# Two-layer hybrid trunk: attention, FFT mixing, pooling and state-space branches

A Trainium2 kernel in Tile, and a series of changes to it. Each change is traced through the code, then its result is given.

Each of the two layers normalizes a 1024-channel, 1040-position hidden state in three column chunks and feeds four branches: attention, FFT mixing, pooling and a state-space scan over ten blocks of 104 positions. Matrix products run on TensorE into PSUM banks, mostly as three products of high and low float32r parts, while VectorE and ScalarE evacuate them and, together with GpSimd, split and scale. Python generators emit the work, and `weave` interleaves several of them by step counts, so a `yield` fixes where one stream's instructions stand against another's. Most large operands share 32 SBUF slots of tag "big", and intermediate results are parked in DRAM tiles. The framework tracks every tile access in the emitted order and creates the semaphores, so a read sees the writes that were emitted before it.

## The inputs

The reference program's inputs, by name, type and shape:

~~~text
x: float32 [1, 1024, 1024]
meta_tokens: float32 [16, 1024]
norm_w: float32 [2, 1024]
w_in: float32 [2, 1024, 4880]
w_out: float32 [2, 2048, 1024]
pool_w: float32 [2, 4, 128, 128]
pool_scale: float32 [2, 512]
fourier_w: float32 [2, 512, 512]
conv_w: float32 [2, 4, 1024]
conv_b: float32 [2, 1024]
dt_bias: float32 [2, 2, 8]
a_log: float32 [2, 2, 8]
d_skip: float32 [2, 8]
ssd_norm_w: float32 [2, 512]
q_norm_w: float32 [2, 64]
k_norm_w: float32 [2, 64]
~~~

## The kernel

This version passes the check below. Parts that the changes do not touch are left out, as marked.

~~~python
from contextlib import ExitStack
from itertools import islice
import numpy as np
import concourse.bass as bass
import concourse.tile as tile
from concourse import mybir
from concourse._compat import with_exitstack
F32 = mybir.dt.float32
F32R = mybir.dt.float32r
AF = mybir.ActivationFunctionType
ALU = mybir.AluOpType
AX = mybir.AxisListType
PSUM = bass.MemoryType.PSUM
DRAM = bass.MemoryType.DRAM
D = 1024
SEQ = 1024
NM = 16
L = NM + SEQ
DEPTH = 2
EPS = 1e-6
CH = [(0, 348), (348, 346), (694, 346)]
SLOT = 1056
QC = 104
NQ = L // QC
KT = 9
HALF = L // 2
KCH = [(0, 262), (262, 260)]
WINDOWS = (2, 4, 8, 16)
T_UP, T_GP, T_FA, T_FB, T_GF, T_XBC, T_Z, T_Q, T_K, T_V, T_GA = 0, 4, 8, 10, 12, 16, 24, 28, 32, 33, 34
NT = 38
V_NW, V_PS, V_CW, V_CB, V_SN, V_DS, V_QN, V_KN, V_DTB, V_AL = 0, 8, 12, 44, 52, 56, 60, 61, 62, 63
NV = 64
C_ID, C_BLK, C_MF, C_MB, C_RC, C_RC_END = 0, 128, 256, 360, 464, 464 + 96
NC = C_RC_END
MARKS = []
@with_exitstack
def hybrid_trunk(ctx: ExitStack, tc: tile.TileContext, io, out, depth=DEPTH, taps=None):
    nc = tc.nc
    taps = taps or {}
    def tap(name, ap, idx=None):
        if name in taps:
            nc.sync.dma_start(taps[name] if idx is None else taps[name][idx], ap)
    const = ctx.enter_context(tc.tile_pool(name="const", bufs=1))
    bigp = ctx.enter_context(tc.tile_pool(name="bigp", bufs=1))
    wp = ctx.enter_context(tc.tile_pool(name="wp", bufs=2))
    smp = ctx.enter_context(tc.tile_pool(name="smp", bufs=2))
    psp = ctx.enter_context(tc.tile_pool(name="psp", bufs=2, space=PSUM))
    drp = ctx.enter_context(tc.tile_pool(name="drp", bufs=1, space=DRAM))
    ct = const.tile([128, NC], F32, name="ct")
    nc.sync.dma_start(ct, io["consts"])
    vecs = const.tile([128, DEPTH * NV], F32, name="vecs")
    nc.sync.dma_start(vecs, io["vecs"])
    ident = ct[:, C_ID:C_ID + 128]
    blk = ct[:, C_BLK:C_BLK + 128]
    ones = const.tile([128, 128], F32, name="ones")
    nc.vector.memset(ones, 1.0)
    epst = const.tile([128, 1], F32, name="epst")
    nc.vector.memset(epst, EPS)
    FW, TW = 17, 20
    NBIG, NBB = 32, 5
    WB = (4, 5)
    PB, LAG = 4, 2
    GK = 2
    FB = (8, 7, 0, 2, 3, 2, 9, 11)
    GA = (50, 50, 50, 20)
    PS, WF = 50, 1.3
    FN = (10, 17, 17, 17, 27)
    PC = 8 // GK
    uid = [0]
    def nm(s):
        uid[0] += 1
        return f"{s}{uid[0]}"
    def big(dt=F32):
        return bigp.tile([128, SLOT], dt, name=nm("big"), tag="big", bufs=NBIG)
    SMB = {"n": 6, "s": 4}
    def sm(tag="n", dt=F32):
        pool = phase["p"] if tag == "q" else smp
        return pool.tile([128, 348], dt, name=nm("sm" + tag), tag="sm" + tag, bufs=phase["q"] if tag == "q" else SMB[tag])
    phase = {}
    def chunk_tile(tag, dt=F32):
        return phase["p"].tile([128, 348], dt, name=nm(tag), tag=tag, bufs=PB)
    def bb():
        return phase["p"].tile([128, 8 * QC], F32, name=nm("bb"), tag="bb", bufs=NBB)
    PSB = {"mm": 2, "sc": 3, "pv": 1, "xx": 2}
    def ps(tag):
        return psp.tile([128, 512], F32, name=nm("ps" + tag), tag=tag, bufs=PSB[tag])
    def f(ap):
        return ap.bitcast(F32)
    def split(hi, lo, src):
        nc.scalar.copy(hi, src)
        nc.vector.tensor_tensor(lo, src, f(hi), op=ALU.subtract)
    def mm3(out_ps, ah, al, bh, bl, start, stop):
        nc.tensor.matmul(out_ps, ah, bh, start=start, stop=False)
        nc.tensor.matmul(out_ps, ah, bl, start=False, stop=False)
        nc.tensor.matmul(out_ps, al, bh, start=False, stop=stop)
    def rstd(ssum, cw, n, tag="n"):
        lt = sm(tag)
        nc.scalar.activation(lt[:, :cw], ssum, AF.Ln, bias=epst, scale=1.0 / n)
        y = sm(tag)
        nc.scalar.activation(y[:, :cw], lt[:, :cw], AF.Exp, scale=-0.5)
        u = sm(tag)
        nc.scalar.activation(u[:, :cw], y[:, :cw], AF.Square)
        nc.vector.scalar_tensor_tensor(u[:, :cw], ssum, n * EPS, u[:, :cw], op0=ALU.add, op1=ALU.mult)
        nc.vector.tensor_scalar(u[:, :cw], u[:, :cw], -0.5 / n, 1.5, op0=ALU.mult, op1=ALU.add)
        nc.vector.tensor_tensor(y[:, :cw], y[:, :cw], u[:, :cw], op=ALU.mult)
        return y
    class S:
        pass
    def vec(l, col, n=1):
        return vecs[:, l * NV + col:l * NV + col + n]
    def prenorm(l, src):
        h = [big() for _ in range(8)]
        hh = [big(F32R) for _ in range(8)]
        hl = [big(F32R) for _ in range(8)]
        for ci, (c0, cw) in enumerate(CH):
            for d in range(8):
                nc.sync.dma_start(h[d][:, c0:c0 + cw], src(d, ci))
        for c0, cw in CH:
            acc = [chunk_tile("pl"), chunk_tile("pl")]
            for d in range(4):
                for i, eng in ((0, nc.gpsimd), (1, nc.vector)):
                    sq = acc[i] if d == 0 else chunk_tile("pf")
                    nc.scalar.activation(sq[:, :cw], h[4 * i + d][:, c0:c0 + cw], AF.Square)
                    if d:
                        eng.tensor_tensor(acc[i][:, :cw], acc[i][:, :cw], sq[:, :cw], op=ALU.add)
            ss = ps("xx")
            for i in range(2):
                nc.tensor.matmul(ss[:, :cw], ones, acc[i][:, :cw], start=(i == 0), stop=(i == 1))
            rs = rstd(ss[:, :cw], cw, D)
            for d in range(8):
                t = sm()
                hi, lo = hh[d][:, c0:c0 + cw], hl[d][:, c0:c0 + cw]
                nc.vector.scalar_tensor_tensor(t[:, :cw], h[d][:, c0:c0 + cw], vec(l, V_NW + d), rs[:, :cw], op0=ALU.mult, op1=ALU.mult)
                nc.scalar.copy(hi, t[:, :cw])
                (nc.vector if d % 2 else nc.gpsimd).tensor_tensor(lo, t[:, :cw], f(hi), op=ALU.subtract)
        return hh, hl
    def wsplit(raws, cols=128):
        r = []
        for raw in raws:
            wh = wp.tile([128, 4, 128], F32R, name=nm("wh"), tag="wh", bufs=WB[1])
            wl = wp.tile([128, 4, 128], F32R, name=nm("wl"), tag="wl", bufs=WB[1])
            split(wh[:, :, :cols], wl[:, :, :cols], raw)
            r += [(wh[:, k, :cols], wl[:, k, :cols]) for k in range(4)]
        return r
    def wraw(src, cols=128):
        w = wp.tile([128, 4, 128], F32, name=nm("wr"), tag="wr", bufs=WB[0])
        nc.sync.dma_start(w[:, :, :cols], src)
        return w[:, :, :cols]
    def proj(s, w, evac, cols=128):
        for ci, (c0, cw) in enumerate(CH):
            p = ps("mm")
            for k in range(8):
                mm3(p[:cols, :cw], *w[k], s.hh[k][:, c0:c0 + cw], s.hl[k][:, c0:c0 + cw], k == 0, k == 7)
                if k % GK == GK - 1 and k < 7:
                    yield
            evac(ci, c0, cw, p[:cols, :cw])
            yield
    def win(l, t):
        return wsplit([wraw(io["w1"][l, t, :, 4 * i:4 * i + 4]) for i in range(2)])
    def proj_copy(s, w, off=0):
        t = big()
        yield from proj(s, w, lambda ci, c0, cw, p: nc.scalar.copy(t[:, off + c0:off + c0 + cw], p))
        return t
    def keep_raw(s, key, i, w, n, cols=128):
        if key not in s.gd:
            s.gd[key] = drp.tile([n, cols, L], F32, name=nm("gd"))
        def evac(ci, c0, cw, p):
            t = sm("s")
            nc.scalar.copy(t[:cols, :cw], p)
            nc.sync.dma_start(s.gd[key][i, :, c0:c0 + cw], t[:cols, :cw])
        yield from proj(s, w, evac, cols)
    def spill(l, s, t0, n, key):
        for i in range(n):
            yield from keep_raw(s, key, i, win(l, t0 + i), n)
    def spill_dt(l, s):
        yield from keep_raw(s, "dt", 0, wsplit([wraw(io["wdt"][l, :, k:k + 4], 40) for k in (0, 4)], 40), 1, 40)
    def fft_proj(l, s):
        for i in range(2):
            c = 1 - i
            for kind in range(2):
                ws = []
                for k in (0, 4):
                    a = wraw(io["w1"][l, T_FA + i, :, k:k + 4])
                    b = wraw(io["w1"][l, T_FB + i, :, k:k + 4])
                    r = (a, b)[kind]
                    nc.vector.tensor_tensor(r[:, :, c:], a[:, :, c:], b[:, :, c:], op=(ALU.add, ALU.subtract)[kind])
                    ws += wsplit([r])
                u = yield from proj_copy(s, ws)
                def fold(o, u, op):
                    nc.vector.tensor_tensor(o[:, 1:HALF], u[:, 1:HALF], u[:, HALF + 1:L][:, ::-1], op=op)
                if i == 0 and kind == 1:
                    y = big()[0:1, 0:HALF + 1]
                    nc.vector.tensor_copy(y, u[0:1, 0:HALF + 1])
                    fold(y, u[0:1], ALU.add)
                    nc.sync.dma_start(s.md["ny"], y)
                if kind == 1:
                    nc.vector.memset(u[:, 0:1], 0.0)
                fold(u, u, (ALU.add, ALU.subtract)[kind])
                n = HALF + 1 - kind
                nc.sync.dma_start(s.md["r"][2 * i + kind, :, :n], u[:, :n])
                yield
    def silu_(aps):
        for ap in aps:
            nc.scalar.activation(ap, ap, AF.Silu)
        tc.keep_in_program_order(nc.scalar.preload_act_table_set("natural_log_exp_and_others"))
    def gates(src, n0, n):
        g = [big() for _ in range(n)]
        for i in range(n):
            nc.sync.dma_start(g[i][:, :L], src[n0 + i])
        silu_([t[:, :L] for t in g])
        return g
    def parts(o):
        hi, lo = big(F32R), big(F32R)
        split(hi[:, :L], lo[:, :L], o)
        return hi, lo
    def load_mixed(s, key):
        m = [[big(F32R) for _ in range(4)] for _ in range(2)]
        for c0, cw in CH:
            for k in range(4):
                t = sm("s")
                nc.sync.dma_start(t[:, :cw], s.md[key][k, :, c0:c0 + cw])
                split(m[0][k][:, c0:c0 + cw], m[1][k][:, c0:c0 + cw], t[:, :cw])
        return m
    def outproj(l, g, mixed, src, dst, chunks=(0, 1, 2), off=0, pool=False):
        mh, ml = mixed()
        for d in range(8):
            w = wsplit([wraw(io["w2"][l, g, d])])
            for ci in chunks:
                c0, cw = CH[ci]
                ht = sm("s")[:, :cw]
                nc.sync.dma_start(ht, src(d, ci))
                p = ps("mm")
                for k in range(4):
                    mm3(p[:, :cw], *w[k], mh[k][:, c0:c0 + cw], ml[k][:, c0:c0 + cw], k == 0, k == 3)
                if pool:
                    t = sm("s")[:, :cw]
                    nc.scalar.copy(t, p[:, :cw])
                    nc.gpsimd.tensor_tensor(ht, ht, t, op=ALU.add)
                else:
                    nc.vector.tensor_tensor(ht, ht, p[:, :cw], op=ALU.add)
                skip = max(off - c0, 0)
                nc.sync.dma_start(dst(d, ci), ht[:, skip:])
                yield
    def pool_group(l, s, g):
# ... lines 245 to 285 left out
        yield
    def fft_tables(l, s):
        cc = big()
        nc.sync.dma_start(cc[:, :1026], io["cc"])
        t = [big() for _ in range(4)]
        cN = t[2][0:1, 512:512 + 257]
        nc.sync.dma_start(cN, io["cn"])
        a = [t[i][:, 0:512] for i in range(4)]
        nc.vector.memset(t[2][0:1, 0:512], 0.0)
        wn = t[3][0:1, 512:1024]
        nc.sync.dma_start(a[0], io["fw"][l, 0])
        nc.sync.dma_start(a[1], io["fw"][l, 1])
        nc.sync.dma_start(t[2][1:128, 0:512], io["fw"][l, 2, 1:128])
        nc.sync.dma_start(a[3], io["fw"][l, 3])
        nc.sync.dma_start(wn, io["fw"][l, 2, 0:1])
        we = [t[0][:, 512:1024], t[1][:, 512:1024]]
        wo = [a[2], a[3]]
        for i in range(2):
            nc.vector.tensor_tensor(we[i], a[i], a[2 + i], op=ALU.add)
            nc.vector.tensor_tensor(wo[i], a[i], a[2 + i], op=ALU.subtract)
        def keep(i, p, rows):
            o = big()
            nc.scalar.copy(o[rows, 0:512], p)
            nc.sync.dma_start(s.md["t"][i, rows], o[rows, 0:512])
        every = slice(0, 128)
        for c in range(2):
            p = ps("xx")
            for m in range(2):
                nc.tensor.matmul(p, cc[:, m * 257 + c * 128:m * 257 + c * 128 + 128], we[m], start=(m == 0), stop=False)
            nc.tensor.matmul(p, cN[:, c * 128:c * 128 + 128], wn, start=False, stop=True)
            keep(c, p, every)
            yield
        for c in range(2):
            p = ps("xx")
            for m in range(2):
                nc.tensor.matmul(p, cc[:, 514 + m * 256 + c * 128:514 + m * 256 + c * 128 + 128], wo[m], start=(m == 0), stop=(m == 1))
            keep(2 + c, p, every)
            yield
        p = ps("xx")
        for m in range(2):
            nc.tensor.matmul(p[0:1, :], cc[:, m * 257 + 256:m * 257 + 257], we[m], start=(m == 0), stop=False)
        nc.tensor.matmul(p[0:1, :], cN[:, 256:257], wn, start=False, stop=True)
        keep(4, p[0:1, :], slice(0, 1))
        yield
    def fft_inner(l, s):
        def load(src, rows, n):
            t, r = big(), big(F32R)
            nc.sync.dma_start(t[rows, :n], src)
            split(r[rows, 0:n], r[rows, 528:528 + n], t[rows, :n])
            return r[rows, 0:n], r[rows, 528:528 + n]
        every, one = slice(0, 128), slice(0, 1)
        fe, fo, m1, m2 = [], [], [], []
        for j in range(2):
            m1.append(load(s.md["t"][j], every, 512))
            fe.append(load(s.md["r"][2 * j], every, HALF + 1))
            yield
        mn = load(s.md["t"][4, 0:1], one, 512)
        ny = load(s.md["ny"], one, HALF + 1)
        for j in range(2):
            m2.append(load(s.md["t"][2 + j], every, 512))
            fo.append(load(s.md["r"][2 * j + 1, :, :HALF], every, HALF))
            yield
        s.uc, s.us = [], []
        for n in range(5):
            n0 = n * 128
            for kind in range(2):
                nn = min(128, HALF + 1 - kind - n0)
                src, m = ((fe, m1), (fo, m2))[kind]
                p = ps("xx")
                cut = lambda x: [a[:, n0:n0 + nn] for a in x]
                for c in range(2):
                    mm3(p[:nn], *cut(src[c]), *m[c], c == 0, c == 1 and kind == 1)
                if kind == 0:
                    mm3(p[:nn], *cut(ny), *mn, False, True)
                o = big(F32R)
                split(o[:nn, 0:512], o[:nn, 512:1024], p[:nn])
                (s.uc, s.us)[kind].append(o)
            yield
    def fft_outer(l, s):
        y = [big() for _ in range(4)]
        for ki, (k0, kw) in enumerate(KCH):
            w = min(kw, HALF + 1 - k0)
            r0 = 1 if k0 == 0 else 0
            r1 = min(kw, HALF - k0)
            for kind in range(2):
                tab = []
                for n in range(0, 5, 2):
                    t = big(F32R)
                    m = min(2, 5 - n)
                    nc.gpsimd.dma_start(t[:, :m * 524].rearrange("p (n k) -> p n k", n=m), io["dl"][ki, kind, :, n:n + m])
                    tab += [t[:, i * 524:i * 524 + 524] for i in range(m)]
                u = (s.uc, s.us)[kind]
                for d in range(4):
                    p = ps("xx")
                    for n in range(5):
                        nn = min(128, HALF + 1 - kind - n * 128)
                        mm3(p[:, :kw], u[n][:nn, d * 128:d * 128 + 128], u[n][:nn, 512 + d * 128:512 + d * 128 + 128],
                            tab[n][:nn, 0:kw], tab[n][:nn, 262:262 + kw], n == 0, n == 4)
                    lo, up = y[d][:, k0:k0 + w], y[d][:, L - k0 - r1 + 1:L - k0 - r0 + 1][:, ::-1]
                    if kind == 0:
                        nc.scalar.copy(lo, p[:, :w])
                    else:
                        nc.vector.tensor_tensor(up, lo[:, r0:r1], p[:, r0:r1], op=ALU.add)
                        nc.vector.tensor_tensor(lo, lo, p[:, :w], op=ALU.subtract)
                    yield
        s.fy = y
    def fft_mix(l, s):
        g = s.gf
        s.fm = [], []
        for d in range(4):
            nc.vector.tensor_tensor(s.fy[d][:, :L], s.fy[d][:, :L], g[d][:, :L], op=ALU.mult)
            for x, y in zip(s.fm, parts(s.fy[d][:, :L])):
                x.append(y)
            yield
    def qk_chunk(l, s, wcol, c0, cw, p):
        raw = sm("q")
        nc.scalar.copy(raw[:, :cw], p)
        sq = sm("q")
        nc.scalar.activation(sq[:, :cw], raw[:, :cw], AF.Square)
        ss = ps("xx")
        nc.tensor.matmul(ss[:, :cw], blk, sq[:, :cw], start=True, stop=True)
        rs = rstd(ss[:, :cw], cw, 64, "q")
        nc.vector.scalar_tensor_tensor(raw[:, :cw], raw[:, :cw], vec(l, wcol), rs[:, :cw], op0=ALU.mult, op1=ALU.mult)
        sw = sm("q")
        nc.vector.stream_shuffle(sw[:, :cw], raw[:, :cw], [i ^ 1 for i in range(32)])
        cos, sin = sm(), sm()
        nc.sync.dma_start(cos[:, :cw], io["cosT"][:, c0:c0 + cw])
        nc.sync.dma_start(sin[:, :cw], io["sinT"][:, c0:c0 + cw])
        nc.gpsimd.tensor_tensor(raw[:, :cw], raw[:, :cw], cos[:, :cw], op=ALU.mult)
        nc.vector.tensor_tensor(sw[:, :cw], sw[:, :cw], sin[:, :cw], op=ALU.mult)
        nc.vector.tensor_tensor(raw[:, :cw], raw[:, :cw], sw[:, :cw], op=ALU.add)
        return raw
    def att_kv(l, s):
        s.k1 = [big(F32R) for _ in range(2)]
        s.k3 = [big(F32R) for _ in range(2)]
        for v in range(2):
            nc.gpsimd.memset(f(s.k3[v])[64:65, :L], 1.0)
        def evac(ci, c0, cw, p):
            r = qk_chunk(l, s, V_KN, c0, cw, p)
            cs = slice(c0, c0 + cw)
            for v in range(2):
                src = r[64 * v:64 * v + 64, :cw]
                nc.scalar.copy(s.k1[v][0:64, cs], src)
                nc.scalar.copy(s.k1[v][64:128, cs], src)
                nc.vector.tensor_tensor(s.k3[v][0:64, cs], src, f(s.k1[v])[64 * v:64 * v + 64, cs], op=ALU.subtract)
        vt = big()
        streams = [proj(s, win(l, T_K), evac), proj(s, win(l, T_V), lambda ci, c0, cw, p: nc.scalar.copy(vt[:, c0:c0 + cw], p))]
        for _ in CH:
            for g in streams:
                yield from islice(g, PC)
        s.vt = [big(F32R)[:, :1024].rearrange("p (k v c) -> p k v c", v=2, c=128) for _ in range(2)]
        s.vt.append(phase["p"].tile([128, 1, 2, 128], F32R, name=nm("vt"), tag="vt", bufs=1))
        for k0 in range(0, KT, 4):
            kn = min(4, KT - k0)
            rows = 128 if k0 < 8 else L - 1024
            p = ps("xx")
            for k in range(kn):
                nc.tensor.transpose(p[:rows, k * 128:k * 128 + 128], vt[:, (k0 + k) * 128:(k0 + k) * 128 + rows], ident)
            pv = p[:rows, :kn * 128].rearrange("p (k v c) -> p k v c", v=2, c=64)
            for v in range(2):
                hi = s.vt[k0 // 4][:rows, 0:kn, v, 0:64]
                lo = s.vt[k0 // 4][:rows, 0:kn, v, 64:128]
                split(hi, lo, pv[:, :, v])
        yield
    def att_q(l, s, t):
        s1 = [big(F32R) for _ in range(2)]
        def evac(ci, c0, cw, p):
            r = qk_chunk(l, s, V_QN, c0, cw, p)
            cs = slice(c0, c0 + cw)
            for e in range(2):
                src = r[64 * e:64 * e + 64, :cw]
                hi = s1[e][64 * e:64 * e + 64, cs]
                nc.scalar.copy(hi, src)
                nc.vector.tensor_tensor(s1[e][64 - 64 * e:128 - 64 * e, cs], src, f(hi), op=ALU.subtract)
        yield from proj(s, win(l, T_Q + t), evac)
        s.s1[t] = s1
        yield
    def att_max(l, s, t):
        s1, k1 = s.s1[t], s.k1[t // 2]
        mx = phase["p"].tile([128, KT, 2, 3], F32, name=nm("mx"), tag="mx", bufs=2)
        nc.gpsimd.memset(mx[:, KT - 1], 0.0)
        s.q2[t] = [big(F32R) for _ in range(2)]
        for e in range(2):
            nc.gpsimd.dma_start(s.q2[t][e][0:64, :L], s1[e][64 * e:64 * e + 64, :L])
        for e in range(2):
            for q in range(KT):
                qn = min(128, L - q * 128)
                for ci, (c0, cw) in enumerate(CH):
                    p = ps("sc")
                    nc.tensor.matmul(p[:qn, :cw], s1[e][:, q * 128:q * 128 + qn], k1[:, c0:c0 + cw], start=True, stop=True)
                    nc.vector.tensor_reduce(mx[:qn, q, e, ci:ci + 1], p[:qn, :cw], axis=AX.X, op=ALU.max)
                yield
        mneg = phase["p"].tile([128, KT, 33], F32, name=nm("mneg"), tag="mneg", bufs=2)
        nc.gpsimd.memset(mneg, 0.0)
        for e in range(2):
            nc.vector.tensor_reduce(mneg[:, :, 32 * e], mx[:, :, e], axis=AX.X, op=ALU.max, negate=True)
        for q0 in range(0, KT, 4):
            p = ps("xx")
            n = 0
            for q in range(q0, min(q0 + 4, KT)):
                qn = min(128, L - q * 128)
                nc.tensor.transpose(p[:33, n:n + qn], mneg[:qn, q, :], ident[:qn, :qn])
                n += qn
            for e in range(2):
                nc.scalar.copy(s.q2[t][e][64:65, q0 * 128:q0 * 128 + n], p[32 * e:32 * e + 1, :n])
        yield
    def att_main(l, s, t):
        v = t // 2
        s1, q2, k1, k3 = s.s1[t], s.q2[t], s.k1[v], s.k3[v]
        o = big()
        work = [(c0, cw, e, k) for c0, cw in CH for e in range(2) for k in range(KT)]
        ring, hold = {}, {}
        def score(i):
# ... lines 499 to 502 left out
            p = ps("sc")
            nc.tensor.matmul(p[:kn, :cw], k1[:, kr], s1[e][:, cs], start=True, stop=False)
            nc.tensor.matmul(p[:kn, :cw], k3[0:65, kr], q2[e][0:65, cs], start=False, stop=True)
            pf, ph, pl = chunk_tile("pf"), chunk_tile("ph", F32R), chunk_tile("pl", F32R)
            nc.scalar.activation(pf[:kn, :cw], p[:kn, :cw], AF.Exp, scale=0.125)
            nc.scalar.copy(ph[:kn, :cw], pf[:kn, :cw])
            nc.vector.tensor_tensor(pl[:kn, :cw], pf[:kn, :cw], f(ph)[:kn, :cw], op=ALU.subtract)
            if k == 0:
                hold["first"] = pf
                hold["acc", e] = phase["p"].tile([128, 348], F32, name=nm("acc"), tag="acc", bufs=2)
            else:
                acc = hold["acc", e]
                a = hold["first"] if k == 1 else acc
                nc.gpsimd.tensor_tensor(acc[:kn, :cw], a[:kn, :cw], pf[:kn, :cw], op=ALU.add)
            ring[i] = (ph, pl)
        def weigh(i):
            c0, cw, e, k = work[i]
# ... lines 520 to 556 left out
    def ssd_dt(l, s):
        s.csd = drp.tile([NQ, 2, 8, QC], F32, name=nm("csd"))
        s.ecd = drp.tile([NQ, 2, 8, QC], F32, name=nm("ecd"))
        s.ded = drp.tile([2, 8, NQ], F32, name=nm("ded"))
        s.tkd = drp.tile([NQ, QC, 144], F32, name=nm("tkd"))
        R = slice(0, 40)
        a = wp.tile([40, 1], F32, name=nm("a"), tag="a", bufs=1)
        nc.scalar.activation(a, vec(l, V_AL)[R], AF.Exp)
        nc.vector.tensor_scalar(a, a, -1.0, None, op0=ALU.mult)
        for q0 in range(0, NQ, 2):
# ... lines 567 to 587 left out
            ce = wp.tile([40, 4], F32, name=nm("ce"), tag="ce", bufs=2)[:, :n]
# ... lines 589 to 609 left out
    def ssd_conv(l, s, t):
        x = big()
        nc.vector.memset(x[:, 0:2], 0.0)
        nc.vector.memset(x[:, 2 + L:4 + L], 0.0)
        yield from proj(s, win(l, T_XBC + t), lambda ci, c0, cw, p: nc.scalar.copy(x[:, 2 + c0:2 + c0 + cw], p))
        y = big()
        nc.scalar.activation(y[:, :L], x[:, 0:L], AF.Identity, bias=vec(l, V_CB + t), scale=vec(l, V_CW + t))
        for j in range(1, 4):
            nc.vector.scalar_tensor_tensor(y[:, :L], x[:, j:j + L], vec(l, V_CW + 8 * j + t), y[:, :L], op0=ALU.mult, op1=ALU.add)
        nc.sync.dma_start(s.md["x"][t], y[:, :L])
        yield
    def ssd_tok(s, q):
# ... lines 622 to 630 left out
        return px, bt
    def hv(ap):
        return ap.rearrange("p (j a c) -> p j a c", a=2, c=64)
    def ssd_state(s, i, q, x, bt, st, xw, new, tag="pv"):
        w = s.tok[q][:, 64 + 32 * i:72 + 32 * i].rearrange("p (a j) -> p j a", j=4)
        for a in range(2):
# ... lines 637 to 647 left out
        return new
    def ssd_off(s, q, st, tag):
        qs = slice(q * QC, (q + 1) * QC)
        p = ps(tag)
# ... lines 652 to 654 left out
    def ssd_load(l, s):
        s.decb = phase["p"].tile([128, 2, 8, NQ], F32, name=nm("decb"), tag="decb", bufs=1)
        nc.sync.dma_start(s.decb, s.ded.rearrange("a r q -> (a r q)").partition_broadcast(128))
        s.tok = []
        s.gap = phase["p"].tile([QC, NQ, 8], F32, name=nm("gap"), tag="gap", bufs=1)
        for q0 in (0, 5):
            t = big()[:QC, :720].rearrange("t (q c) -> t q c", c=144)
            nc.sync.dma_start(t, s.tkd[q0:q0 + 5].rearrange("q t c -> t q c"))
            s.tok += [t[:, i] for i in range(5)]
            nc.vector.tensor_tensor(s.gap[:, q0:q0 + 5], t[:, :, 32:40], t[:, :, 0:8], op=ALU.subtract)
        s.xbc = [big() for _ in range(8)]
        for t in (4, 5, 0, 1, 2, 3, 6, 7):
            nc.sync.dma_start(s.xbc[t][:, :L], s.md["x"][t])
        silu_([s.xbc[t][:, :L] for t in (4, 5, 0, 1, 2, 3, 6, 7)])
        yield
    def ssd_bwd(l, s):
        s.sb = {}
        st = None
        for q in range(NQ - 1, 0, -1):
            px, bt = ssd_tok(s, q)
            xw = big()[:QC, :512]
            if q % 2:
                t = big()
            st = ssd_state(s, 1, q, px, bt, st, xw, t[:, 512 * (q % 2):512 * (q % 2) + 512], ("pv", "xx")[q % 2])
            s.sb[q - 1] = st
            yield
    def ssd_fwd(l, s):
# ... lines 682 to 685 left out
        def prepare(q):
            qs = slice(q * QC, (q + 1) * QC)
            tok = s.tok[q]
            rf, rb = vr(bb()[:QC]), vr(bb()[:QC])
            nc.sync.dma_start(rf, s.csd[q, 0].partition_broadcast(QC))
            nc.sync.dma_start(rb, s.csd[q, 1].partition_broadcast(QC))
            px, bt = ssd_tok(s, q)
            xx = big()
            xt, xw = xx[:QC, :512], xx[:QC, 512:1024]
            nc.scalar.copy(xt, px[:QC])
            pc = ps("xx")
            for g in range(2):
                nc.tensor.matmul(pc[:QC, g * QC:(g + 1) * QC], s.xbc[4 + g][:, qs], s.xbc[6 + g][:, qs], start=True, stop=True)
            cfb = phase["p"].tile([128, 4 * QC], F32, name=nm("cfb"), tag="cfb", bufs=1)[:QC].rearrange("p (g t) -> p g t", t=QC)
            cf, cb = cfb[:, 0:2], cfb[:, 2:4]
            pcv = pc[:QC, :2 * QC].rearrange("p (g t) -> p g t", t=QC)
            nc.vector.tensor_tensor(cf, pcv, mf.unsqueeze(1).broadcast_to([QC, 2, QC]), op=ALU.mult)
            nc.vector.tensor_tensor(cb, pcv, mb.unsqueeze(1).broadcast_to([QC, 2, QC]), op=ALU.mult)
            for r in range(8):
                nc.vector.scalar_tensor_tensor(rf[:, r], rb[:, r], s.gap[:, q, r:r + 1], rf[:, r], op0=ALU.add, op1=ALU.min)
                nc.scalar.activation(rf[:, r], rf[:, r], AF.Exp, bias=tok[:, r:r + 1])
            for r in range(8):
                g = (r % 4) // 2
                nc.scalar.activation(rb[:, r], cb[:, g], AF.Copy, scale=tok[:, 136 + r:137 + r])
                nc.vector.scalar_tensor_tensor(rb[:, r], cf[:, g], tok[:, 104 + r:105 + r], rb[:, r], op0=ALU.mult, op1=ALU.add)
            nc.gpsimd.tensor_tensor(rb, rb, rf, op=ALU.mult)
            ready[q] = (xt, xw, bt, rb)
        def finish(q, st):
            qs = slice(q * QC, (q + 1) * QC)
            xt, xw, bt, rb = ready.pop(q)
            e = vr(big())
            for a in range(2):
                nc.sync.dma_start(e[64 * a:64 * a + 64].rearrange("p (i j) t -> p i j t", i=2), s.ecd[q, :, 4 * a:4 * a + 4].partition_broadcast(64))
            if q < NQ - 1:
                pb = ssd_off(s, q, s.sb[q], "sc")
                nc.vector.tensor_tensor(e[:, 4:8], pb.rearrange("p (j t) -> p j t", t=QC), e[:, 4:8], op=ALU.mult)
            if q > 0:
                pf = ssd_off(s, q, st, "pv")
                nc.vector.tensor_tensor(e[:, 0:4], pf.rearrange("p (j t) -> p j t", t=QC), e[:, 0:4], op=ALU.mult)
            new = None
            if q < NQ - 1:
                new = ssd_state(s, 0, q, xt, bt, st, xw, s.sf[:, 512 * (q % 2):512 * (q % 2) + 512])
            if 0 < q < NQ - 1:
                nc.gpsimd.tensor_tensor(e[:, 0:4], e[:, 0:4], e[:, 4:8], op=ALU.add)
            y = e[:, 4:8] if q == 0 else e[:, 0:4]
            pd = ps("xx")
            for r in range(8):
                a, j = r // 4, r % 4
                h = 2 * j + a
                nc.tensor.matmul(pd[64 * a:64 * a + 64, j * QC:(j + 1) * QC], xt[:, h * 64:h * 64 + 64], rb[:, r], start=True, stop=True)
            nc.vector.tensor_tensor(y, y, pd[:, :4 * QC].rearrange("p (j t) -> p j t", t=QC), op=ALU.add)
            for j in range(4):
                nc.vector.scalar_tensor_tensor(s.y[j][:, qs], s.xbc[j][:, qs], vec(l, V_DS + j), y[:, j], op0=ALU.mult, op1=ALU.add)
            return new
        s.sf = big()
        st = norm = None
        for q in range(NQ + 1):
            if q < NQ:
                prepare(q)
            if norm is not None:
                next(norm, None)
                norm = None
            if q < NQ:
                yield
            if q:
                st = finish(q - 1, st)
                ci = next((i for i, (c0, cw) in enumerate(CH) if (q - 1) * QC < c0 + cw <= q * QC), None)
                if ci is not None:
                    norm = ssd_fin(l, s, ci)
                    next(norm)
                yield
        next(norm, None)
        yield
    def ssd_fin(l, s, ci):
        c0, cw = CH[ci]
        cs = slice(c0, c0 + cw)
        z = phase["p"].tile([128, 4, 348], F32, name=nm("z"), tag="z", bufs=1)
        nc.sync.dma_start(z[:, :, :cw], s.gd["z"][:, :, cs].rearrange("j p t -> p j t"))
        silu_([z[:, :, :cw]])
        acc = sm("s")
        for j in range(4):
            y = s.y[j][:, cs]
            nc.vector.tensor_tensor(y, y, z[:, j, :cw], op=ALU.mult)
            sq = acc if j == 0 else sm()
            nc.scalar.activation(sq[:, :cw], y, AF.Square)
            if j:
                nc.gpsimd.tensor_tensor(acc[:, :cw], acc[:, :cw], sq[:, :cw], op=ALU.add)
        yield
        ss = ps("xx")
        nc.tensor.matmul(ss[:, :cw], ones, acc[:, :cw], start=True, stop=True)
        rs = rstd(ss[:, :cw], cw, 512)
        for j in range(4):
            y = s.y[j][:, cs]
            nc.vector.scalar_tensor_tensor(y, y, vec(l, V_SN + j), rs[:, :cw], op0=ALU.mult, op1=ALU.mult)
    def ssd_parts(s, chunks):
        m = [[big(F32R) for _ in range(4)] for _ in range(2)] if chunks[0] == 0 else s.ym
        s.ym = m
        for ci in chunks:
            c0, cw = CH[ci]
            for j in range(4):
                split(m[0][j][:, c0:c0 + cw], m[1][j][:, c0:c0 + cw], s.y[j][:, c0:c0 + cw])
        return m
    def run(*gens, mark=None):
        if MARKS is not None and mark:
            MARKS.append((mark, len(nc.cur_bb.bb.instructions)))
        for g in gens:
            for _ in g:
                pass
    def weave(*streams):
        st = [[iter(g), n, 0] for g, n in streams]
        while st:
            x = min(st, key=lambda x: (x[2] + 0.5) / x[1])
            x[2] += 1
            if next(x[0], StopIteration) is StopIteration:
                st.remove(x)
            else:
                yield
    def chain(*gens):
        for g in gens:
            yield from g
    nc.scalar.preload_act_table_set("natural_log_exp_and_others")
    def hidden():
        t = [drp.tile([8, 128, cw], F32, name=nm("hd")) for _, cw in CH]
        return lambda d, ci: t[ci][d]
    def by_rows(x, off=0):
        return lambda d, ci: x[d * 128:d * 128 + 128, max(CH[ci][0] - off, 0):sum(CH[ci]) - off]
    hsrc = by_rows(io["xT"])
    for l in range(depth):
        s = S()
        s.md, s.s1, s.q2, s.xbc, s.z, s.gd = {}, {}, {}, {}, [], {}
        scope = ExitStack()
        phase["p"], phase["q"] = scope.enter_context(tc.tile_pool(name=nm("attp"), bufs=1)), 5
        s.hh, s.hl = prenorm(l, hsrc)
        for d in range(8):
            tap(f"hn{l}", f(s.hh[d])[:, :L], d)
        fill = chain(spill(l, s, T_UP, 4, "u"), spill(l, s, T_GP, 4, "p"), spill_dt(l, s), spill(l, s, T_GF, 4, "f"), ssd_dt(l, s), spill(l, s, T_Z, 4, "z"), fft_proj(l, s),
                     *[ssd_conv(l, s, t) for t in range(8)])
        for g, shape in (("a", [4, 128, L]), ("p", [4, 128, L]), ("t", [5, 128, 512]), ("r", [4, 128, HALF + 1]), ("ny", [1, HALF + 1])):
            s.md[g] = drp.tile(shape, F32, name=nm("md"))
        s.md["x"] = drp.tile([8, 128, L], F32, name=nm("md"))
        run(att_kv(l, s), mark="kv")
        run(fft_tables(l, s), mark="tables")
        run(weave((chain(att_q(l, s, 0), att_max(l, s, 0)), 3 * PC + 17), (islice(fill, FN[0] * PC), FN[0] * PC)), mark="kvq")
        for t in range(4):
            if t < 3:
                side = [att_q(l, s, t + 1), att_max(l, s, t + 1)]
            else:
                side = [pool_group(l, s, g) for g in range(4)]
            n = FN[t + 1] * PC
            if t < 3:
                run(weave((att_main(l, s, t), 57 + 3 * PC), (chain(*side), 20 + 3 * PC), (islice(fill, n), n)), mark=f"att{t}")
        d0, d1, d2 = [hidden() for _ in range(3)]
        fill2 = chain(outproj(l, 0, lambda: load_mixed(s, "p"), hsrc, d0), outproj(l, 1, lambda: s.fm, d0, d2), outproj(l, 3, lambda: s.am, d2, d1, pool=True))
        run(weave((att_main(l, s, 3), 57 + 3 * PC), (chain(*side), PS), (chain(fill, islice(fill2, FB[0])), WF * (n + FB[0]))), mark="att3")
        def stage(gen, steps, n, mark):
            run(weave((gen, steps), (islice(fill2, n), n)), mark=mark)
        scope.close()
        phase["p"], phase["q"] = scope.enter_context(tc.tile_pool(name=nm("ssdp"), bufs=1)), 3
        stage(fft_inner(l, s), 9, FB[1], "fft inner")
        outer = fft_outer(l, s)
        stage(islice(outer, 4), 4, FB[3], "fft outer")
        s.gf = gates(s.gd["f"], 0, 4)
        stage(islice(outer, 9), 9, FB[4], "fft outer 2")
        run(ssd_load(l, s), mark="load")
        stage(outer, 3, FB[5], "fft outer 3")
        run(fft_mix(l, s), islice(fill2, 24 - sum(FB[:6])), mark="mix")
        bwd = ssd_bwd(l, s)
        stage(islice(bwd, 4), 4, FB[6], "bwd")
        s.am = load_mixed(s, "a")
        stage(bwd, 5, FB[7], "bwd2")
        last = l == depth - 1
        hsrc = by_rows(out, NM) if last else hidden()
        tail = lambda chunks: outproj(l, 2, lambda: ssd_parts(s, chunks), d1, hsrc, chunks, NM if last else 0)
        fwd = ssd_fwd(l, s)
        n = 48 - FB[6] - FB[7]
        stage(islice(fwd, FW), FW, n, "fwd")
        run(weave((fwd, 22 - FW), (tail((0, 1)), TW)), mark="fwd, out ssd")
        scope.close()
        run(tail((2,)), mark="out ssd")
def _rnd12(x):
    b = np.ascontiguousarray(x, np.float32).view(np.uint32).astype(np.uint64)
    b = (b + 0x7FF + ((b >> 12) & 1)) & 0xFFFFF000
    return b.astype(np.uint32).view(np.float32)
def _constants():
    f32 = np.float32
    c = np.zeros((128, NC), f32)
    c[:, C_ID:C_ID + 128] = np.eye(128)
    c[:, C_BLK:C_BLK + 128] = np.kron(np.eye(2), np.ones((64, 64)))
    i = np.arange(QC)
    c[:QC, C_MF:C_MF + QC] = i[None, :] >= i[:, None]
    c[:QC, C_MB:C_MB + QC] = i[None, :] <= i[:, None]
    for g, w in enumerate(WINDOWS):
        for t in range(w // 2):
            c[:, C_RC + 24 * g + t] = f32(w) / f32(t + w // 2)
# ... lines 880 to 883 left out
    m = np.arange(257)
    ang = 2 * np.pi / 512 * ((m[:, None] * m[None, :]) % 512)
    cm, sn = np.cos(ang) * sc, np.sin(ang) * sc
    cn = np.ascontiguousarray(cm[256:257], f32)
    cc = np.concatenate([cm[:128], cm[128:256], sn[:128, :256], sn[128:256, :256]], 1).astype(f32)
    n = np.arange(640)
    k = np.arange(522)
    ang = 2 * np.pi / L * ((n[:, None] * k[None, :]) % L)
    dl = np.zeros((2, 2, 128, 5, 524), f32)
    for kind, tab in ((0, np.cos(ang)), (1, np.sin(ang))):
        tab = np.where(n[:, None] <= HALF, tab, 0.0)
        hi = _rnd12(tab)
        lo = _rnd12(tab - hi)
        for ki, (k0, kw) in enumerate(KCH):
            for o, part in ((0, hi), (262, lo)):
                dl[ki, kind, :, :, o:o + kw] = part[:, k0:k0 + kw].reshape(5, 128, kw).transpose(1, 0, 2)
    rows = np.repeat(np.arange(16, dtype=f32), 64)
    cols = np.tile(np.arange(64, dtype=f32), 16)
    z = np.zeros(NM, f32)
    rows, cols = np.concatenate([z, rows]), np.concatenate([z, cols])
    freqs = (f32(10000.0) ** (-np.arange(0, 32, 2, dtype=f32) / f32(32))).astype(f32)
    ang = np.concatenate([rows[:, None] * freqs, cols[:, None] * freqs], 1).astype(f32).astype(np.float64)
    cos, sin = np.cos(ang), np.sin(ang)
    cosT = np.repeat(cos, 2, 1).T
    sinT = np.stack([-sin, sin], 2).reshape(L, 64).T
    cosT = np.ascontiguousarray(np.tile(cosT, (2, 1)), f32)
    sinT = np.ascontiguousarray(np.tile(sinT, (2, 1)), f32)
    return {"consts": c, "cc": cc, "cn": cn, "dl": dl, "cosT": cosT, "sinT": sinT}
def _layout(i):
# ... lines 913 to 933 left out
    for l in range(DEPTH):
        col = lambda x: x.reshape(-1, 128).T
        v += [col(a["norm_w"][l]), col(a["pool_scale"][l]), col(a["conv_w"][l].reshape(-1)), col(a["conv_b"][l]),
              col(a["ssd_norm_w"][l]), col(np.repeat(a["d_skip"][l], 64)), col(np.tile(a["q_norm_w"][l], 2)), col(np.tile(a["k_norm_w"][l], 2)),
# ... lines 938 to 942 left out
def kernel(**inputs):
# ... lines 944 to 947 left out
    io = {k: nc.dram_tensor(k, v.shape, mybir.dt.from_np(v.dtype), kind="ExternalInput").ap() for k, v in arrays.items()}
    out = nc.dram_tensor("out", (D, SEQ), F32, kind="ExternalOutput").ap()
# ... lines 950 to 954 left out
~~~

## The check

Each version is built for the chip and then run in the instruction-level simulator with its race detector on. The run must end, and the outputs must be finite and agree with the reference within bounds. A version can fail by a data race (a PSUM bank conflict among them), a semaphore race, a deadlock, NaN or inf, wrong values, a read of memory that it has not written, or a refusal by the build. The simulator fills memory that was never written with NaN and refuses most reads of bytes that still belong to an earlier tile. Tile gives a tile its slot at its first write; tiles of one tag take their slots in the order in which the code first writes them, while other ready work may be reordered; a deadlock over slots is found when the kernel is built.

## Change 1, to the kernel above

~~~diff
--- before.py
+++ after.py
@@ -419,7 +419,7 @@
         s.k1 = [big(F32R) for _ in range(2)]
         s.k3 = [big(F32R) for _ in range(2)]
         for v in range(2):
-            nc.gpsimd.memset(f(s.k3[v])[64:65, :L], 1.0)
+            nc.vector.memset(f(s.k3[v])[64:65, :L], 1.0)
         def evac(ci, c0, cw, p):
             r = qk_chunk(l, s, V_KN, c0, cw, p)
             cs = slice(c0, c0 + cw)
@@ -463,7 +463,7 @@
     def att_max(l, s, t):
         s1, k1 = s.s1[t], s.k1[t // 2]
         mx = phase["p"].tile([128, KT, 2, 3], F32, name=nm("mx"), tag="mx", bufs=2)
-        nc.gpsimd.memset(mx[:, KT - 1], 0.0)
+        nc.vector.memset(mx[:, KT - 1], 0.0)
         s.q2[t] = [big(F32R) for _ in range(2)]
         for e in range(2):
             nc.gpsimd.dma_start(s.q2[t][e][0:64, :L], s1[e][64 * e:64 * e + 64, :L])
@@ -476,7 +476,7 @@
                     nc.vector.tensor_reduce(mx[:qn, q, e, ci:ci + 1], p[:qn, :cw], axis=AX.X, op=ALU.max)
                 yield
         mneg = phase["p"].tile([128, KT, 33], F32, name=nm("mneg"), tag="mneg", bufs=2)
-        nc.gpsimd.memset(mneg, 0.0)
+        nc.vector.memset(mneg, 0.0)
         for e in range(2):
             nc.vector.tensor_reduce(mneg[:, :, 32 * e], mx[:, :, e], axis=AX.X, op=ALU.max, negate=True)
         for q0 in range(0, KT, 4):
@@ -742,20 +742,14 @@
         for q in range(NQ + 1):
             if q < NQ:
                 prepare(q)
-            if norm is not None:
-                next(norm, None)
-                norm = None
-            if q < NQ:
                 yield
             if q:
                 st = finish(q - 1, st)
+                yield
                 ci = next((i for i, (c0, cw) in enumerate(CH) if (q - 1) * QC < c0 + cw <= q * QC), None)
                 if ci is not None:
-                    norm = ssd_fin(l, s, ci)
-                    next(norm)
-                yield
-        next(norm, None)
-        yield
+                    ssd_fin(l, s, ci)
+                    yield
     def ssd_fin(l, s, ci):
         c0, cw = CH[ci]
         cs = slice(c0, c0 + cw)
@@ -770,7 +764,6 @@
             nc.scalar.activation(sq[:, :cw], y, AF.Square)
             if j:
                 nc.gpsimd.tensor_tensor(acc[:, :cw], acc[:, :cw], sq[:, :cw], op=ALU.add)
-        yield
         ss = ps("xx")
         nc.tensor.matmul(ss[:, :cw], ones, acc[:, :cw], start=True, stop=True)
         rs = rstd(ss[:, :cw], cw, 512)
@@ -845,9 +838,9 @@
         outer = fft_outer(l, s)
         stage(islice(outer, 4), 4, FB[3], "fft outer")
         s.gf = gates(s.gd["f"], 0, 4)
-        stage(islice(outer, 9), 9, FB[4], "fft outer 2")
+        stage(islice(outer, 8), 8, FB[4], "fft outer 2")
         run(ssd_load(l, s), mark="load")
-        stage(outer, 3, FB[5], "fft outer 3")
+        stage(outer, 4, FB[5], "fft outer 3")
         run(fft_mix(l, s), islice(fill2, 24 - sum(FB[:6])), mark="mix")
         bwd = ssd_bwd(l, s)
         stage(islice(bwd, 4), 4, FB[6], "bwd")
@@ -859,7 +852,7 @@
         fwd = ssd_fwd(l, s)
         n = 48 - FB[6] - FB[7]
         stage(islice(fwd, FW), FW, n, "fwd")
-        run(weave((fwd, 22 - FW), (tail((0, 1)), TW)), mark="fwd, out ssd")
+        run(weave((fwd, 23 - FW), (tail((0, 1)), TW)), mark="fwd, out ssd")
         scope.close()
         run(tail((2,)), mark="out ssd")
 def _rnd12(x):
~~~

This change moves the k3, mx and mneg memsets to nc.vector, makes ssd_fin a plain function called after a yield in ssd_fwd, and splits fft_outer 4/8/4 around ssd_load. Two things are to be checked: whether chunk 1 of s.y is fully normalized within the first FW yields, before ssd_parts reads it, and whether fft_outer's last tab tiles can get "big" slots after ssd_load's tiles.

ssd_fwd now yields after `prepare(q)`, after `finish(q - 1, st)` and after `ssd_fin(l, s, ci)`. Without a yield of its own ssd_fin is a plain function, so the call emits its whole body. The chunk ends 348, 694 and 1040 select q = 4, 7 and 10. Yield 1 belongs to q = 0, yields 2 to 7 to q = 1 to 3, 8 to 10 to q = 4, 11 to 14 to q = 5 and 6, and 15 to 17 to q = 7. Chunk 1's ssd_fin is emitted before yield 17, so with FW = 17 the reads of ssd_parts follow it.

The last three tab tiles are now first written after ssd_load's ten tiles. Still in use are four y, four s.gf, five s.us and eight tiles from `load_mixed(s, "p")`: 21 + 10 + 3 = 34 against NBIG = 32.

The eight are read last by the final four of that outproj's 24 steps. Those steps write no "big" tile and need no tab, and no step of fft_outer or ssd_load takes their tags "wr", "wh", "wl", "sms" and "mm", so they can be issued ahead and return eight slots. No circle closes.

Verdict: it passes the check.

Result: the version passed the check.

## Change 2, on top of change 1

~~~diff
--- before.py
+++ after.py
@@ -738,7 +738,7 @@
                 nc.vector.scalar_tensor_tensor(s.y[j][:, qs], s.xbc[j][:, qs], vec(l, V_DS + j), y[:, j], op0=ALU.mult, op1=ALU.add)
             return new
         s.sf = big()
-        st = norm = None
+        st = None
         for q in range(NQ + 1):
             if q < NQ:
                 prepare(q)
@@ -764,6 +764,7 @@
             nc.scalar.activation(sq[:, :cw], y, AF.Square)
             if j:
                 nc.gpsimd.tensor_tensor(acc[:, :cw], acc[:, :cw], sq[:, :cw], op=ALU.add)
+        yield
         ss = ps("xx")
         nc.tensor.matmul(ss[:, :cw], ones, acc[:, :cw], start=True, stop=True)
         rs = rstd(ss[:, :cw], cw, 512)
~~~

This change drops the name norm from the initial assignment in ssd_fwd and puts a yield in ssd_fin between the sum of squares and its matmul. Two things are to be checked: whether the call ssd_fin(l, s, ci) in ssd_fwd runs the whole body of ssd_fin, and whether every chunk of s.y is gated and normalized before ssd_parts splits it.

The new `yield` stands in the body of ssd_fin, after the sum of squares. A Python function with a yield anywhere in its body is a generator function: calling it returns an object and executes none of its statements. In ssd_fwd the call is the bare `ssd_fin(l, s, ci)`; nothing stores the object or passes it to `next`. At q = 4, 7 and 10 the z load, `silu_([z[:, :, :cw]])`, the product with z, the matmul with `ones` and the V_SN scaling are therefore never emitted.

The last writer of s.y is then the line in finish, `nc.vector.scalar_tensor_tensor(s.y[j][:, qs], ...`. Seventeen yields of fwd include finish(0) to finish(6), columns 0 to 727, so ssd_parts finds columns 0:694 filled with finite sums that are neither gated nor normalized. Chunk 2 is in the same state when `tail((2,))` runs.

outproj multiplies these raw sums by the output weights and adds them to the hidden state in both layers, so the outputs are wrong in every chunk.

Verdict: it gives wrong values.

Result: the version gave wrong values.

~~~text
output 0 (1, 1024, 1024): relative error 8.157e-01 (under 2e-2 is asked for); farthest at (0, 485, 724): 3.7812185287475586 for -14.627128601074219
~~~

## Change 3, to the kernel above

~~~diff
--- before.py
+++ after.py
@@ -66,6 +66,7 @@
     PS, WF = 50, 1.3
     FN = (10, 17, 17, 17, 27)
     PC = 8 // GK
+    PN, PG, TB = (2, 2, 2), ((0, 2, 4, 6),) * 3, 3
     uid = [0]
     def nm(s):
         uid[0] += 1
@@ -108,32 +109,34 @@
         pass
     def vec(l, col, n=1):
         return vecs[:, l * NV + col:l * NV + col + n]
-    def prenorm(l, src):
+    def prenorm(l, s, src):
         h = [big() for _ in range(8)]
-        hh = [big(F32R) for _ in range(8)]
-        hl = [big(F32R) for _ in range(8)]
+        hh = s.hh = [big(F32R) for _ in range(8)]
+        hl = s.hl = [big(F32R) for _ in range(8)]
         for ci, (c0, cw) in enumerate(CH):
             for d in range(8):
                 nc.sync.dma_start(h[d][:, c0:c0 + cw], src(d, ci))
-        for c0, cw in CH:
-            acc = [chunk_tile("pl"), chunk_tile("pl")]
-            for d in range(4):
-                for i, eng in ((0, nc.gpsimd), (1, nc.vector)):
-                    sq = acc[i] if d == 0 else chunk_tile("pf")
-                    nc.scalar.activation(sq[:, :cw], h[4 * i + d][:, c0:c0 + cw], AF.Square)
-                    if d:
-                        eng.tensor_tensor(acc[i][:, :cw], acc[i][:, :cw], sq[:, :cw], op=ALU.add)
+        for ci, (c0, cw) in enumerate(CH):
             ss = ps("xx")
-            for i in range(2):
-                nc.tensor.matmul(ss[:, :cw], ones, acc[i][:, :cw], start=(i == 0), stop=(i == 1))
+            n = PN[ci]
+            for i in range(n):
+                eng = (nc.gpsimd, nc.vector)[i % 2]
+                for d in range(i, 8, n):
+                    sq = chunk_tile("pl" if d == i else "pf")
+                    nc.scalar.activation(sq[:, :cw], h[d][:, c0:c0 + cw], AF.Square)
+                    if d == i:
+                        acc = sq
+                    else:
+                        eng.tensor_tensor(acc[:, :cw], acc[:, :cw], sq[:, :cw], op=ALU.add)
+                nc.tensor.matmul(ss[:, :cw], ones, acc[:, :cw], start=(i == 0), stop=(i == n - 1))
             rs = rstd(ss[:, :cw], cw, D)
             for d in range(8):
                 t = sm()
                 hi, lo = hh[d][:, c0:c0 + cw], hl[d][:, c0:c0 + cw]
                 nc.vector.scalar_tensor_tensor(t[:, :cw], h[d][:, c0:c0 + cw], vec(l, V_NW + d), rs[:, :cw], op0=ALU.mult, op1=ALU.mult)
                 nc.scalar.copy(hi, t[:, :cw])
-                (nc.vector if d % 2 else nc.gpsimd).tensor_tensor(lo, t[:, :cw], f(hi), op=ALU.subtract)
-        return hh, hl
+                (nc.gpsimd if d in PG[ci] else nc.vector).tensor_tensor(lo, t[:, :cw], f(hi), op=ALU.subtract)
+            yield
     def wsplit(raws, cols=128):
         r = []
         for raw in raws:
@@ -815,16 +818,24 @@
         s.md, s.s1, s.q2, s.xbc, s.z, s.gd = {}, {}, {}, {}, [], {}
         scope = ExitStack()
         phase["p"], phase["q"] = scope.enter_context(tc.tile_pool(name=nm("attp"), bufs=1)), 5
-        s.hh, s.hl = prenorm(l, hsrc)
-        for d in range(8):
-            tap(f"hn{l}", f(s.hh[d])[:, :L], d)
+        pre = prenorm(l, s, hsrc)
+        next(pre)
         fill = chain(spill(l, s, T_UP, 4, "u"), spill(l, s, T_GP, 4, "p"), spill_dt(l, s), spill(l, s, T_GF, 4, "f"), ssd_dt(l, s), spill(l, s, T_Z, 4, "z"), fft_proj(l, s),
                      *[ssd_conv(l, s, t) for t in range(8)])
         for g, shape in (("a", [4, 128, L]), ("p", [4, 128, L]), ("t", [5, 128, 512]), ("r", [4, 128, HALF + 1]), ("ny", [1, HALF + 1])):
             s.md[g] = drp.tile(shape, F32, name=nm("md"))
         s.md["x"] = drp.tile([8, 128, L], F32, name=nm("md"))
+        if TB == 0:
+            run(fft_tables(l, s), mark="tables")
+        next(pre)
+        if TB == 1:
+            run(fft_tables(l, s), mark="tables")
+        run(pre)
+        if TB == 2:
+            run(fft_tables(l, s), mark="tables")
         run(att_kv(l, s), mark="kv")
-        run(fft_tables(l, s), mark="tables")
+        if TB == 3:
+            run(fft_tables(l, s), mark="tables")
         run(weave((chain(att_q(l, s, 0), att_max(l, s, 0)), 3 * PC + 17), (islice(fill, FN[0] * PC), FN[0] * PC)), mark="kvq")
         for t in range(4):
             if t < 3:
~~~

This change makes prenorm a generator that yields after each chunk, stores s.hh and s.hl itself, regroups the squares by PN, and places fft_tables by TB. Two things are to be checked: whether all three chunks of s.hh and s.hl are written before att_kv reads them, and whether each ss accumulates all eight squares exactly once with its acc tile intact until the matmul.

The first `next(pre)` sets s.hh and s.hl and emits chunk 0. The second `next(pre)` stands outside the TB tests and emits chunk 1; `run(pre)` emits chunk 2 and ends the generator. With TB = 3 fft_tables runs only after `run(att_kv(l, s), mark="kv")`. Columns 0:348, 348:694 and 694:1040 of all sixteen tiles are thus written ahead of proj's first matmul in the code, and the tracked accesses make the matmuls wait for those writes.

With n = 2, `range(i, 8, n)` gives d = 0, 2, 4, 6 and then 1, 3, 5, 7, so each square enters once. The square at `d == i` goes into a "pl" tile that becomes acc, and one engine adds the other three. The matmul for i = 0 is emitted before acc is rebound. A "pl" slot, one of PB = 4, is released only after that matmul has read it.

ss gets start=True at i = 0 only. The Trainium skill's page "PSUM — Partial Sum Buffer" says that such a first matmul overwrites and a later one accumulates, so ss holds both halves.

Verdict: it passes the check.

Result: the version passed the check.

## Change 4, on top of change 1

~~~diff
--- before.py
+++ after.py
@@ -463,7 +463,7 @@
     def att_max(l, s, t):
         s1, k1 = s.s1[t], s.k1[t // 2]
         mx = phase["p"].tile([128, KT, 2, 3], F32, name=nm("mx"), tag="mx", bufs=2)
-        nc.vector.memset(mx[:, KT - 1], 0.0)
+        nc.gpsimd.memset(mx[:, KT - 1], 0.0)
         s.q2[t] = [big(F32R) for _ in range(2)]
         for e in range(2):
             nc.gpsimd.dma_start(s.q2[t][e][0:64, :L], s1[e][64 * e:64 * e + 64, :L])
@@ -476,7 +476,7 @@
                     nc.vector.tensor_reduce(mx[:qn, q, e, ci:ci + 1], p[:qn, :cw], axis=AX.X, op=ALU.max)
                 yield
         mneg = phase["p"].tile([128, KT, 33], F32, name=nm("mneg"), tag="mneg", bufs=2)
-        nc.vector.memset(mneg, 0.0)
+        nc.gpsimd.memset(mneg, 0.0)
         for e in range(2):
             nc.vector.tensor_reduce(mneg[:, :, 32 * e], mx[:, :, e], axis=AX.X, op=ALU.max, negate=True)
         for q0 in range(0, KT, 4):
@@ -742,6 +742,10 @@
         for q in range(NQ + 1):
             if q < NQ:
                 prepare(q)
+            if norm is not None:
+                next(norm, None)
+                norm = None
+            if q < NQ:
                 yield
             if q:
                 st = finish(q - 1, st)
@@ -852,7 +856,7 @@
         fwd = ssd_fwd(l, s)
         n = 48 - FB[6] - FB[7]
         stage(islice(fwd, FW), FW, n, "fwd")
-        run(weave((fwd, 23 - FW), (tail((0, 1)), TW)), mark="fwd, out ssd")
+        run(weave((fwd, 22 - FW), (tail((0, 1)), TW)), mark="fwd, out ssd")
         scope.close()
         run(tail((2,)), mark="out ssd")
 def _rnd12(x):
~~~

This change returns the mx and mneg memsets to nc.gpsimd, adds a block in ssd_fwd that resumes norm if set, and weights the last fwd stage by 22 - FW. Two things are to be checked: whether chunk 1 of s.y is normalized within FW yields, before ssd_parts reads it, and whether the zeros in mx and mneg land before nc.vector.tensor_reduce writes there.

`st = norm = None` sets norm, and the loop calls `ssd_fin(l, s, ci)` as a plain function without assigning norm. The added test is false on every pass, and the yields stay where they were: 1 for q = 0, 2 to 7 for q = 1 to 3, 8 to 10 for q = 4, 11 to 14 for q = 5 and 6, 15 to 17 for q = 7. ssd_fin for chunk 1 is emitted before yield 17, so ssd_parts reads normalized columns. The weight 22 - FW = 5 only paces the six yields left, since weave drops a stream at StopIteration. They write s.y from column 694 up, while the tail reads 0:694.

mx and mneg come from `phase["p"]`, an SBUF pool. The Trainium skill's page "GPSIMD Engine Reference" bars that engine from PSUM and lists memset among its operations. Each memset precedes in the code the tensor_reduce that overlaps it: 16 rows of mx[:, 8], and columns 0 and 32 of mneg. Tracked write-after-write and read-after-write dependencies hold VectorE behind both memsets, so the remaining zeros are present when the final maximum and the transposes read them.

Verdict: it passes the check.

Result: the version passed the check.

## Change 5, to the kernel above

~~~diff
--- before.py
+++ after.py
@@ -742,10 +742,6 @@
         for q in range(NQ + 1):
             if q < NQ:
                 prepare(q)
-            if norm is not None:
-                next(norm, None)
-                norm = None
-            if q < NQ:
                 yield
             if q:
                 st = finish(q - 1, st)
~~~

This change deletes from the loop in ssd_fwd the block that resumes a pending norm after prepare, and puts the yield directly under prepare. Two things are to be checked: whether the second half of ssd_fin runs for each of the three chunks, and whether s.y holds normalized values for chunks 0 and 1 when ssd_parts first reads it.

ssd_fin is a generator with one yield: before it come the z gate and the sum of squares, after it the matmul with `ones`, rstd and the scaling by V_SN. The loop creates one at q = 4, 7 and 10, for chunks 0, 1 and 2, and `next(norm)` emits the first half. What remains to emit a second half is the single `next(norm, None)` behind the loop. At q = 7 `norm = ssd_fin(l, s, ci)` rebinds norm, and chunk 0's generator is dropped at its yield; at q = 10 the same happens to chunk 1's. Only chunk 2 gets its second half.

The count of yields is unchanged, and yield 15 closes q = 7. Within FW = 17 finish(0) to finish(7) and both gates for columns 0:694 are therefore emitted. ssd_parts then splits s.y for chunks 0 and 1, which holds gated sums never multiplied by rs or by the V_SN weights.

No later line normalizes them. outproj adds products of unnormalized values to the hidden state at columns 0:694 in both layers, and the outputs there are wrong.

Verdict: it gives wrong values.

Result: the version gave wrong values.

~~~text
output 0 (1, 1024, 1024): relative error 6.065e-01 (under 2e-2 is asked for); farthest at (0, 488, 610): 0.22422271966934204 for 16.377531051635742
~~~

## Change 6, to the kernel above

~~~diff
--- before.py
+++ after.py
@@ -56,7 +56,7 @@
     nc.vector.memset(ones, 1.0)
     epst = const.tile([128, 1], F32, name="epst")
     nc.vector.memset(epst, EPS)
-    FW, TW = 17, 20
+    FW, TW = 22, 20
     NBIG, NBB = 32, 5
     WB = (4, 5)
     PB, LAG = 4, 2
@@ -749,7 +749,11 @@
                 yield
             if q:
                 st = finish(q - 1, st)
+                yield
                 ci = next((i for i, (c0, cw) in enumerate(CH) if (q - 1) * QC < c0 + cw <= q * QC), None)
+                if norm is not None:
+                    next(norm, None)
+                    norm = None
                 if ci is not None:
                     norm = ssd_fin(l, s, ci)
                     next(norm)
@@ -859,7 +863,7 @@
         fwd = ssd_fwd(l, s)
         n = 48 - FB[6] - FB[7]
         stage(islice(fwd, FW), FW, n, "fwd")
-        run(weave((fwd, 22 - FW), (tail((0, 1)), TW)), mark="fwd, out ssd")
+        run(weave((fwd, 31 - FW), (tail((0, 1)), TW)), mark="fwd, out ssd")
         scope.close()
         run(tail((2,)), mark="out ssd")
 def _rnd12(x):
~~~

This change adds a yield after finish and a second resume of norm in ssd_fwd, raises FW to 22, and weights the last fwd stage by 31 - FW. Two things are to be checked: whether both halves of ssd_fin for chunk 1 lie within the first 22 yields, before ssd_parts reads s.y, and whether each norm generator is resumed before norm is rebound.

Each pass from q = 1 to 9 now yields three times: after prepare, after finish and at its end. With one yield at q = 0, yields 17 to 19 belong to q = 6 and 20 to 22 to q = 7. After yield 21 chunk 1 is selected, `norm = ssd_fin(l, s, ci)` and `next(norm)` emit the gate and the sum of squares, and yield 22 follows. The second half, with the matmul on `ones`, rstd and the V_SN scaling, stands after `prepare(8)`, before yield 23. FW = 22 stops one yield short of it.

The weave that follows compares 0.5/20 = 0.025 for the tail with 0.5/9 = 0.056 for fwd, so the tail steps first. Its first step calls ssd_parts, which splits chunk 1, columns 348:694, gated but not normalized. The scaling emitted afterwards is ordered behind these reads and cannot reach the split copies.

No generator is lost by rebinding: chunk 0's is resumed at q = 5, chunk 1's at q = 8, chunk 2's after the loop. outproj still uses unnormalized values for chunk 1 in both layers.

Verdict: it gives wrong values.

Result: the version gave wrong values.

~~~text
output 0 (1, 1024, 1024): relative error 4.328e-01 (under 2e-2 is asked for); farthest at (0, 488, 610): 0.40924984216690063 for 16.377531051635742
~~~

## Change 7, on top of change 3

~~~diff
--- before.py
+++ after.py
@@ -825,17 +825,8 @@
         for g, shape in (("a", [4, 128, L]), ("p", [4, 128, L]), ("t", [5, 128, 512]), ("r", [4, 128, HALF + 1]), ("ny", [1, HALF + 1])):
             s.md[g] = drp.tile(shape, F32, name=nm("md"))
         s.md["x"] = drp.tile([8, 128, L], F32, name=nm("md"))
-        if TB == 0:
-            run(fft_tables(l, s), mark="tables")
-        next(pre)
-        if TB == 1:
-            run(fft_tables(l, s), mark="tables")
-        run(pre)
-        if TB == 2:
-            run(fft_tables(l, s), mark="tables")
         run(att_kv(l, s), mark="kv")
-        if TB == 3:
-            run(fft_tables(l, s), mark="tables")
+        run(fft_tables(l, s), mark="tables")
         run(weave((chain(att_q(l, s, 0), att_max(l, s, 0)), 3 * PC + 17), (islice(fill, FN[0] * PC), FN[0] * PC)), mark="kvq")
         for t in range(4):
             if t < 3:
~~~

This change removes the TB branches and the later next(pre) and run(pre) calls, leaving one next(pre), then att_kv, then fft_tables. Two things are to be checked: whether every column of s.hh and s.hl that proj reads in att_kv has been written by prenorm, and whether fft_tables, run after att_kv, finds its "big" slots and its s.md["t"] tile available.

prenorm is a generator that yields after each of its three chunks. The only call that advances it is now the `next(pre)` directly after it is made. That call creates s.hh and s.hl, loads h and emits chunk 0, so columns 0:348 of the sixteen tiles are written. Columns 348:694 and 694:1040 get no writer at all, since pre stays suspended at its first yield.

att_kv takes PC = 4 steps of each projection per chunk, which is three yields inside the k loop plus the one after evac. The K and V projections of chunk 0 read columns 0:348 and are sound. Then the K projection goes to chunk 1, and its first mm3 reads `s.hh[k][:, c0:c0 + cw]` with k = 0, columns 348:694 of s.hh[0]. These bytes were never written in the first layer.

fft_tables stands after att_kv, as it does under TB = 3 in the version it starts from. s.md["t"] exists by then, and 16 + 4 + 2 tiles plus its five leave slots of 32 for keep. That place holds, but the unwritten read in att_kv comes first.

Verdict: it reads memory that it has not written, or goes out of bounds.

Result: the version read memory that it had not written, or went out of bounds.

~~~text
RuntimeError: Attempt to read data for sbuf tensor big10_92 (id: 18) accessed memory that's uninitialized
~~~
